# A change to a kernel

A Trainium2 kernel in Tile for eight cores. Each change is traced through the code before it is run; then its result is given, and at the end why.

## The inputs

From the reference program:

~~~python
D_MODEL = 1024
BATCH = 1
SEQ = 1024
DEPTH = 1
H_A = 4
DK_A = 128
DV_A = 128
W_A = H_A * DV_A
CONV_W = 4
CHUNK = 64
H_B = 4
R_KV = 128
DV_B = 128
W_B = H_B * DV_B
H_IDX = 8
D_IDX = 64
TOPK_MAX = 256
Q_BLOCK = 128
N_BUCKETS = 32
MAX_EXACT = 16
MAX_DIST = 128
EPS = 1e-6
SPLITS = (3 * W_A, W_A, H_A, H_A, H_B * R_KV, R_KV, W_B, H_IDX * D_IDX, D_IDX, H_IDX)
SPLIT_OFFSETS = (3072 // 2, 2048, 2052, 2056, 2568, 2696, 3208, 3720, 3784)
D_IN = 3792
kernel_name = 'hybrid_gdn_dsa_parallel_heads'
_drawn_inputs = setup_float32
def setup_float32(seed: int = 0) -> dict:
    key = jax.random.key(0)
    ks = jax.random.split(key, 16)
    nrm = jax.random.normal
    x = nrm(ks[0], (BATCH, SEQ, D_MODEL), jnp.float32)
    c = nrm(ks[1], (BATCH, D_MODEL), jnp.float32)
    w_ada = nrm(ks[2], (DEPTH, D_MODEL, 3 * D_MODEL), jnp.float32) * (0.5 * D_MODEL ** -0.5)
    b_ada = 0.01 * nrm(ks[3], (DEPTH, 3 * D_MODEL), jnp.float32)
    g_pre = 1.0 + 0.05 * nrm(ks[4], (DEPTH, D_MODEL), jnp.float32)
    w_in = nrm(ks[5], (DEPTH, D_MODEL, D_IN), jnp.float32) * (D_MODEL ** -0.5)
    conv_w = nrm(ks[6], (DEPTH, CONV_W, 3 * W_A), jnp.float32) * (CONV_W ** -0.5)
    a_log = jnp.log(jax.random.uniform(ks[7], (DEPTH, H_A), jnp.float32, 1.0, 16.0))
    dt = jnp.exp(jax.random.uniform(ks[8], (DEPTH, H_A), jnp.float32, math.log(1e-3), math.log(1e-1)))
    dt_bias = dt + jnp.log(-jnp.expm1(-dt))
    g_gdn = 1.0 + 0.05 * nrm(ks[9], (DEPTH, DV_A), jnp.float32)
    g_kv = 1.0 + 0.05 * nrm(ks[10], (DEPTH, R_KV), jnp.float32)
    w_uv = nrm(ks[11], (DEPTH, H_B, R_KV, DV_B), jnp.float32) * (R_KV ** -0.5)
    rel_bias = 0.5 * nrm(ks[12], (N_BUCKETS, H_B), jnp.float32)
    w_out = nrm(ks[13], (DEPTH, W_A + W_B, D_MODEL), jnp.float32) * ((W_A + W_B) ** -0.5)
    g_post = 1.0 + 0.05 * nrm(ks[14], (DEPTH, D_MODEL), jnp.float32)
    return {'x': x, 'c': c, 'w_ada': w_ada, 'b_ada': b_ada, 'g_pre': g_pre, 'w_in': w_in,
            'conv_w': conv_w, 'a_log': a_log, 'dt_bias': dt_bias, 'g_gdn': g_gdn, 'g_kv': g_kv,
            'w_uv': w_uv, 'rel_bias': rel_bias, 'w_out': w_out, 'g_post': g_post}
def setup_float32(seed=0):
    import zlib
    import numpy as np
    out = dict(_drawn_inputs(seed))
    spreads = {}
    factors = {'b_ada': 4.551, 'g_gdn': 3.967, 'g_kv': 7.648, 'rel_bias': 4.409, 'g_post': 3.984}
    for name, (base, spread) in spreads.items():
        noise = np.random.default_rng([zlib.crc32(name.encode()), seed]).standard_normal(out[name].shape)
        drawn = base * np.exp(spread * noise) if base else spread * noise
        out[name] = __import__('jax').numpy.asarray(drawn.astype(out[name].dtype))
    for name, factor in factors.items():
        out[name] = (out[name] * factor).astype(out[name].dtype)
    return out
def setup_inputs():
    return {k: jnp.asarray(v).astype(jnp.bfloat16) for k, v in setup_float32(0).items()}
~~~

## The kernel

This version passes the check below. Parts that the changes do not touch are left out, as marked.

~~~python
import math
import numpy as np
import ml_dtypes
import concourse.bass as bass
import concourse.tile as tile
from concourse import mybir
from concourse.replica_groups import get_cc_xor_peer_info
from concourse.kernels.custom_comms.mesh import tile_mesh_allgather_device, tile_mesh_alltoall_device
F = mybir.dt.float32
B = mybir.dt.bfloat16
A = mybir.AluOpType
AF = mybir.ActivationFunctionType
X = mybir.AxisListType.X
GROUPS = [list(range(8))]
EPS = 1e-6
NB = 11
BIG = 1.0e30
def input_shard_spec():
    return {
        "w_ada": (None, None, ("core_a", "core_b", "hbm")),
        "b_ada": (None, ("core_a", "core_b", "hbm")),
    }
def _bucket_onehot():
    d = 1023 - np.arange(2048)
    n = np.maximum(d, 0)
    nf = np.maximum(n, 1).astype(np.float32)
    large = 16 + (np.log(nf / np.float32(16)) / np.float32(math.log(128 / 16)) * np.float32(16)).astype(np.int32)
    large = np.minimum(large, 31)
    b = np.where(n < 16, n, large)
    oh = np.zeros((32, 2048), np.float32)
    oh[b, np.arange(2048)] = (d >= 0)
    return oh
def _consts():
# ... lines 34 to 40 left out
    for b in (1, 2, 4, 8, 16, 32, 64):
        cols.append(((c // (2 * b) == r // (2 * b)) & (c // b % 2 == 1) & (r // b % 2 == 0)) * (-1.0 if b == 1 else 1.0))
    b = 1
    cols.append(((c // (2 * b) == r // (2 * b)) & (r // b % 2 == 1) & (c // b % 2 == 0)) * -1.0)
# ... lines 45 to 48 left out
def kernel(tc, ins, outs):
    nc = tc.nc
    V, S, G, PE, SP = nc.vector, nc.scalar, nc.gpsimd, nc.tensor, nc.sync
# ... lines 52 to 60 left out
    cap_d = nc.inline_tensor(np.stack([cap, flag], 1), name="rowcap")
    w = 0.49 * 2.0 ** -np.arange(1, NB + 1)
    i9 = np.concatenate([np.arange(9), np.stack([-w, w], 1).reshape(-1)])
    i9 = np.tile(i9.astype(np.float32)[None, :], (128, 1))
    i9_d = nc.inline_tensor(i9, name="iota9")
    pid = SP.partition_id()
    with (
# ... lines 68 to 70 left out
        tc.tile_pool(name="dr", bufs=1, space=bass.MemoryType.DRAM) as dr,
        tc.manual_schedule(engines={mybir.EngineType.SP, mybir.EngineType.PE, mybir.EngineType.Activation, mybir.EngineType.DVE, mybir.EngineType.Pool}),
    ):
        def st(shape, dt, name, tag=None):
            return sb.tile(shape, dt, name=name, tag=tag or name)
        def wt(shape, dt, name, bufs=2, tag=None):
            return wk.tile(shape, dt, name=name, tag=tag or name, bufs=bufs)
        def pa(name, shape=(128, 512), dt=F):
            return ps.tile(list(shape), dt, name=name, tag="pa", bufs=2)
        def pb(name, shape=(128, 1024), dt=F):
            return ps.tile(list(shape), dt, name=name, tag="pb", bufs=2)
        def pc(name, shape=(128, 512), dt=F):
            return ps.tile(list(shape), dt, name=name, tag="pc", bufs=2)
        def after(inst, *deps):
            for d in deps:
                tc.add_manual_dep(inst.ins, d.ins.name, mybir.DependencyInfo(mybir.DependencyClass.Sync, mybir.DependencyReason.DATA), reason="load order")
            return inst
        def behind(dep, inst):
            tc.add_manual_dep(inst.ins, dep.ins.name, mybir.DependencyInfo(mybir.DependencyClass.NoSync, mybir.DependencyReason.DATA), reason="issue order")
            return inst
        def mm(o, l, r, start=True, stop=True, **kw):
            return PE.matmul(o, l, r, start=start, stop=stop, **kw)
        def bc(ap, shape):
            return ap.broadcast_to(shape)
        warm = st([128, 1], F, "warm")
        V.memset(warm[:], 0.0)
        rows = st([64, 128], B, "rows")
        cb = st([128, 18, 128], B, "cb")
        cbv = cb_d[:].rearrange("p (m c) -> p m c", c=128)
        SP.dma_start(out=rows[0:8, :], in_=ins["c"].rearrange("o (k p) -> (o k) p", p=128))
        S.dma_start(out=cb[:, 0, :], in_=cbv[:, 0, :])
        wada = st([128, 8, 384], B, "wada", tag="u6")
        SP.dma_start(out=wada[:], in_=ins["w_ada"][0].rearrange("(k p) c -> p k c", p=128))
        S.activation(out=warm[:], in_=warm[:], func=AF.Silu)
        bada = st([1, 384], B, "bada")
        SP.dma_start(out=bada[:], in_=ins["b_ada"][:, :])
        xr = st([128, 1024], B, "xr")
        SP.dma_start(out=xr[:], in_=ins["x"][0][bass.ds(pid * 128, 128), :])
        xh = st([3, 1024], B, "xh")
        hoff = (pid * 128 + 1021) % 1024
        SP.dma_start(out=xh[:], in_=ins["x"][0][bass.ds(hoff, 3), :])
        SP.dma_start(out=rows[8:16, :], in_=ins["g_pre"].rearrange("o (k p) -> (o k) p", p=128))
        SP.dma_start(out=rows[16:64, :], in_=ins["conv_w"][0].rearrange("j (t p) -> (j t) p", p=128))
        capt = st([128, 2], F, "capt")
        SP.dma_start(out=capt[:], in_=cap_d[bass.ds(pid * 128, 128), :])
        gkv = st([128, 128], B, "gkv")
        SP.dma_start(out=gkv[:], in_=ins["g_kv"].broadcast_to([128, 128]))
        ohw = st([32, 1152], B, "ohw", tag="smask")
        SP.dma_start(out=ohw[:], in_=oh_d[:, bass.ds(896 - pid * 128, 1152)])
        relb = st([32, 4], B, "relb")
        SP.dma_start(out=relb[:], in_=ins["rel_bias"][:, :])
        ident = cb[:, 0, :]
        MS, MI, ML = cb[:, 4, :], cb[:, 5, :], cb[:, 6, :]
# ... lines 124 to 131 left out
        def rsqrt(o, ms, n):
            G.tensor_tensor(out=o, in0=ms, in1=nhalf[0:ms.shape[0], 0:n], op=A.pow)
        pt = ps.tile([128, 64], B, name="rowsT", tag="pa", bufs=2)
        PE.transpose(pt[:, 0:8], rows[0:8, :], ident[0:8, 0:8])
        cgw = st([128, 64], F, "cgw")
        V.tensor_copy(out=cgw[:, 0:8], in_=pt[:, 0:8])
        cs = st([128, 8], F, "cs")
        S.activation(out=cs[:], in_=cgw[:, 0:8], func=AF.Silu)
        chl = st([128, 8, 2], B, "chl")
        V.tensor_copy(out=chl[:, :, 0], in_=cs[:])
        V.tensor_tensor(out=chl[:, :, 1], in0=cs[:], in1=chl[:, :, 0], op=A.subtract)
        pm = pa("pm")
        for i in range(3):
            for k in range(8):
# ... lines 146 to 148 left out
        ss = st([128, 1], F, "ss")
        S.activation(out=junk[:], in_=xr[:], func=AF.Square, accum_out=ss[:])
        V.tensor_scalar(out=ss[:], in0=ss[:], scalar1=1.0 / 1024, scalar2=EPS, op0=A.mult, op1=A.add)
        rstd = st([128, 1], F, "rstd")
# ... lines 153 to 162 left out
        ssh = st([3, 1], F, "ssh")
        S.activation(out=junk[0:3, :], in_=xh[:], func=AF.Square, accum_out=ssh[:])
        fsb = st([4, 1152], B, "fsb", tag="KC")
        V.tensor_scalar(out=ssh[:], in0=ssh[:], scalar1=1.0 / 1024, scalar2=EPS, op0=A.mult, op1=A.add)
# ... lines 167 to 170 left out
        V.tensor_copy(out=rhi[:], in_=rstd[:])
        rlo = st([128, 1], F, "rlo")
        V.tensor_tensor(out=rlo[:], in0=rstd[:], in1=rhi[:], op=A.subtract)
# ... lines 174 to 176 left out
        V.tensor_scalar(out=dhi[:], in0=ident, scalar1=rstd[:], scalar2=None, op0=A.mult)
        i_dlo = V.tensor_scalar(out=dlo[:], in0=ident, scalar1=rlo[:], scalar2=None, op0=A.mult)
        V.tensor_scalar(out=dh3[:], in0=cb[0:3, 0, 0:4], scalar1=rsth[:], scalar2=None, op0=A.mult)
        ptc = ps.tile([128, 64], B, name="convT", tag="pa", bufs=2)
        PE.transpose(ptc[:], rows[:], ident[0:64, 0:64])
        V.tensor_copy(out=cgw[:, 8:64], in_=ptc[:, 8:64])
        diag = st([128, 48, 128], B, "diag", tag="dg12")
        def mkdiag(i):
            e = V if i < 32 else G
            i = 12 * (i % 4) + (i // 4 + 4) % 12
            return e.tensor_scalar(out=diag[:, i, :], in0=ident, scalar1=cgw[:, 16 + i:17 + i], scalar2=None, op0=A.mult)
        V.scalar_tensor_tensor(out=gsc[:], in0=mflat[:, 8:16], scalar=1.0, in1=cgw[:, 8:16], op0=A.add, op1=A.mult)
        after(SP.dma_start(out=wI[:, :, 512:584], in_=w_in[:, :, 3720:3792]), i_mod)
        SP.dma_start(out=wI[:, :, 584:592], in_=w_in[:, :, 2048:2056])
        tri = st([128, 128], F, "tri")
        SP.dma_start(out=tri[:], in_=tri_d[:, :])
        dtb = st([128, 4], B, "dtb")
        SP.dma_start(out=dtb[:], in_=ins["dt_bias"].broadcast_to([128, 4]))
        alog = st([128, 4], B, "alog")
        SP.dma_start(out=alog[:], in_=ins["a_log"].broadcast_to([128, 4]))
        SP.dma_start(out=wG[:, :, 512:1024], in_=w_in[:, :, 512:1024])
        SP.dma_start(out=wI[:, :, 0:512], in_=w_in[:, :, 3208:3720])
        SP.dma_start(out=cb[:, 1:18, :], in_=cbv[:, 1:18, :])
# ... lines 200 to 203 left out
        for k in range(8):
            if k % 4 < 2:
                pxs.append((pb if k < 4 else pa)("px", (128, 256)))
            o = pxs[2 * (k // 4) + k % 2][:, k % 4 // 2 * 128:k % 4 // 2 * 128 + 128]
            mm(o, xr[:, k * 128:k * 128 + 128], dhi[:], True, False)
# ... lines 209 to 212 left out
        def hrow(k):
            src = pxs[2 * (k // 4) + k % 2][:, k % 4 // 2 * 128:k % 4 // 2 * 128 + 128]
            if k % 2 == 0:
                V.tensor_scalar(out=h32[:, k, :], in0=src, scalar1=gsc[:, k:k + 1], scalar2=mflat[:, k:k + 1], op0=A.mult, op1=A.add)
            else:
                S.activation(out=h32[:, k, :], in_=src, func=AF.Identity, scale=gsc[:, k:k + 1], bias=mflat[:, k:k + 1])
        def hhl(k):
            S.copy(out=hhi[:, k - 1:k + 1, 4:132], in_=h32[:, k - 1:k + 1, :])
            V.tensor_tensor(out=hlo[:, k - 1:k + 1, :], in0=h32[:, k - 1:k + 1, :], in1=hhi[:, k - 1:k + 1, 4:132], op=A.subtract)
        for k in (0, 1, 2, 3):
# ... lines 223 to 231 left out
        G.tensor_copy(out=wik2[:, :, 0:64], in_=wI[:, :, 512:576])
        i_wik = G.tensor_copy(out=wik2[:, :, 64:128], in_=wI[:, :, 512:576])
        def qdiags():
            for t in range(4):
                G.tensor_tensor(out=diag[:].rearrange("p (j t) c -> p j t c", j=4)[:, :, t, :], in0=bc(ident[:, None, :], [128, 4, 128]), in1=bc(cgw[:, 16:64].rearrange("p (j t) -> p j t", j=4)[:, :, t:t + 1], [128, 4, 128]), op=A.mult)
        hh = st([128, 8, 4], F, "hh")
        V.tensor_tensor(out=hh[:], in0=pxh[:, 0:32].rearrange("p (k t) -> p k t", t=4), in1=bc(gsc[:, :, None], [128, 8, 4]), op=A.mult)
        V.tensor_tensor(out=hh[:], in0=hh[:], in1=bc(mflat[:, 0:8, None], [128, 8, 4]), op=A.add)
        V.memset(hhi[:, :, 0:1], 0.0)
        V.tensor_scalar(out=hhi[:, :, 1:4], in0=hh[:, :, 0:3], scalar1=capt[:, 1:2], scalar2=None, op0=A.mult)
        for i in range(16):
            mkdiag(i)
        S.activation(out=warm[:], in_=warm[:], func=AF.Exp)
        payi = st([128, 128], B, "payi")
        payc = st([128, 256], B, "payc")
# ... lines 247 to 257 left out
        for i in range(3):
            pf = (pa, pb, pb)[i]("pf")
            mm(pf[0:4, 0:384], relb[:], ohw[:, 384 * i:384 * i + 384], True, True)
            pfs.append(pf)
        hiT = st([128, 128], B, "hiT")
        S.copy(out=hiT[:], in_=pik[:, 0:128])
        ba = st([128, 8], F, "ba")
        V.tensor_copy(out=ba[:], in_=piw[:, 8:16])
        V.tensor_copy(out=payi[0:64, :], in_=hiT[0:64, :])
        i_payi = V.tensor_tensor(out=payi[64:128, :], in0=pik[64:128, 0:128], in1=hiT[64:128, :], op=A.subtract)
        after(SP.dma_start(out=wG[:, :, 1024:1536], in_=w_in[:, :, 1024:1536]), i_payi)
        SP.dma_start(out=wG[:, :, 0:512], in_=w_in[:, :, 0:512])
        KI = st([128, 8, 128], B, "KI")
        tile_mesh_allgather_device(tc, KI[:], payi[:], "R p f -> S p R f", replica_groups=GROUPS)
        SP.dma_start(out=wR[:, :, 1032:1160], in_=w_in[:, :, 2568:2696])
        SP.dma_start(out=wR[:, :, 520:1032], in_=w_in[:, :, 2056:2568])
        caus = st([128, 1024], B, "caus")
        SP.dma_start(out=caus[:], in_=ca_d[:, bass.ds(896 - pid * 128, 1024)])
        iota9 = st([128, 9 + 2 * NB], F, "iota9")
        SP.dma_start(out=iota9[:], in_=i9_d[:, :])
        za = st([128, 4], F, "za")
        V.tensor_tensor(out=za[:], in0=ba[:, 4:8], in1=dtb[:], op=A.add)
        zab = st([128, 4], F, "zab")
        V.tensor_reduce(out=zab[:], in_=za[:, :, None], axis=X, op=A.max, apply_absolute_value=True)
        iw = st([128, 8], F, "iw")
        V.tensor_scalar(out=iw[:], in0=piw[:, 0:8], scalar1=float(8 ** -0.5 * 64 ** -0.5), scalar2=None, op0=A.mult)
        for i in range(16, 24):
            mkdiag(i)
        ea = st([128, 4], F, "ea")
        for i in range(3):
            pf = pfs[i]
            S.copy(out=fsb[:, 384 * i:384 * i + 384], in_=pf[0:4, 0:384])
        S.activation(out=ea[:], in_=alog[:], func=AF.Exp)
        S.activation(out=zab[:], in_=zab[:], func=AF.Exp, scale=-1.0)
        btan = st([128, 4], F, "btan")
        S.activation(out=btan[:], in_=ba[:, 0:4], func=AF.Exp, scale=-1.0)
        S.activation(out=zab[:], in_=zab[:], func=AF.Ln, bias=1.0)
        S.activation(out=warm[:], in_=warm[:], func=AF.Silu)
        V.scalar_tensor_tensor(out=za[:], in0=za[:], scalar=0.0, in1=zab[:], op0=A.max, op1=A.add)
        gg = st([128, 4], F, "gg")
        V.scalar_tensor_tensor(out=gg[:], in0=za[:], scalar=-1.0, in1=ea[:], op0=A.mult, op1=A.mult)
        beta = st([128, 4], F, "beta")
        V.tensor_scalar(out=btan[:], in0=btan[:], scalar1=1.0, scalar2=None, op0=A.add)
# ... lines 301 to 304 left out
        def proj(sl):
            if sl % 4 == 0:
                pus[0] = pb("pu")
            tt = (sl + 4) % 12
            o = pus[0][:, 256 * (sl % 4):256 * (sl % 4) + 132]
            for k in range(8):
                mm(o, wG[:, k, 128 * tt:128 * tt + 128], hhi[:, k, :], k == 0, k == 7)
            if sl % 4 == 3:
                (S.copy if sl > 3 else V.tensor_copy)(out=uT[:, sl - 3:sl + 1, :], in_=pus[0][:].rearrange("p (t c) -> p t c", c=256)[:, :, 0:132])
        def conv(sl):
            if sl % 4 == 0:
                pus[1] = pb("pcv")
            for j in range(4):
                mm(pus[1][:, 128 * (sl % 4):128 * (sl % 4) + 128], uT[:, sl, 1 + j:129 + j], diag[:, 12 * j + (sl + 4) % 12, :], j == 0, j == 3)
            if sl % 4 == 3:
                S.activation(out=y[:, sl - 3:sl + 1, :].rearrange("p a b -> p (a b)"), in_=pus[1][:, 0:512], func=AF.Silu)
        iqh = st([128, 512], B, "iqh")
        iql = st([128, 512], B, "iql")
        Q1 = st([128, 2, 2, 256], B, "Q1")
        Q2 = st([128, 2, 2, 256], B, "Q2")
        def rsq2(o, ms):
            G.tensor_scalar(out=o, in0=ms, scalar1=EPS, scalar2=None, op0=A.add)
            rsqrt(o, o, ms.shape[1])
        def iqmm(u):
            piq = pc("piq")
            for t in range(2):
                for k in range(8):
                    w = wI[:, k, 256 * u + 128 * t:256 * u + 128 * t + 128]
                    mm(piq[:, 128 * t:128 * t + 128], w, hhi[:, k, 4:132], k == 0, False)
                    mm(piq[:, 128 * t:128 * t + 128], w, hlo[:, k, :], False, k == 7)
            return piq
        def iqsplit(u, piq):
            S.copy(out=iqh[:, 256 * u:256 * u + 256], in_=piq[:, 0:256])
            V.tensor_tensor(out=iql[:, 256 * u:256 * u + 256], in0=piq[:, 0:256], in1=iqh[:, 256 * u:256 * u + 256], op=A.subtract)
        def iqstack(u):
            sel = pb("sel")
            cs_ = slice(256 * u, 256 * u + 256)
            mm(sel[:, 0:256], cb[:, 16, :], iqh[:, cs_])
            mm(sel[:, 256:512], cb[:, 17, :], iqh[:, cs_])
            mm(sel[:, 512:768], cb[:, 16, :], iql[:, cs_])
            mm(sel[:, 768:1024], cb[:, 17, :], iql[:, cs_])
            S.copy(out=Q1[:, u, :, :].rearrange("p a b -> p (a b)"), in_=sel[:, 0:512])
            V.tensor_copy(out=Q2[:, u, :, :].rearrange("p a b -> p (a b)"), in_=sel[:, 512:1024])
        acct = st([128, 1024], F, "acct", tag="gp")
        ups = {}
        r2 = st([128, 2, 1024], F, "r2", tag="wI")
        def umm(i):
            t, c = i // 2, i % 2
            pp2 = ups[i] = pb("pe")
            tl = slice(128 * (t % 2), 128 * (t % 2) + 128)
            for o in range(2):
                po = pp2[:, 512 * o:512 * o + 512]
                mm(po, Q1[:, t // 2, o, tl], KI[:, 4 * c:4 * c + 4, :], True, False)
                mm(po, Q2[:, t // 2, o, tl], KI[:, 4 * c:4 * c + 4, :], False, True)
        def urelu(i):
            r = ups[i, "r"] = (wt([128, 1024], F, "relu", 2)[:] if i % 2 else r2[:, i // 2 % 2, :])
            S.activation(out=r, in_=ups[i][:], func=AF.Relu)
        def uadd(i, o):
            t, c = i // 2, i % 2
            r, a, h = ups[i, "r"], acct[:, 512 * c:512 * c + 512], 2 * t + o
            if h == 0:
                V.tensor_scalar(out=a, in0=r[:, 0:512], scalar1=iw[:, 0:1], scalar2=None, op0=A.mult)
            else:
                V.scalar_tensor_tensor(out=a, in0=r[:, 512 * o:512 * o + 512], scalar=iw[:, h:h + 1], in1=a, op0=A.mult, op1=A.add)
        def uadds(i):
            for o in range(2):
                uadd(i, o)
                uadd(i + 1, o)
        def uhalf(i):
            umm(i)
            urelu(i)
        for sl in range(4):
            proj(sl)
        for i in range(24, 32):
            mkdiag(i)
        ssq = st([128, 8], F, "ssq")
        rqk = st([128, 8], F, "rqk")
        fac = st([128, 5, 4], F, "fac")
        qkb = st([128, 3, 4, 128], B, "qkb")
        kv = st([128, 4, 256], B, "kv")
        kg = st([128, 4, 128], B, "kg")
        dg = st([128, 4, 128], B, "dg")
        T3 = st([128, 3, 4, 128], B, "T3")
        junk3 = st([128, 128], B, "junk3")
        def norms(y0, c0):
            for i in range(4):
                if i < 2 or y0 == 8:
                    S.activation(out=junk2[:], in_=y[:, y0 + i, :], func=AF.Square, accum_out=ssq[:, c0 + i:c0 + i + 1])
                else:
                    V.tensor_tensor_reduce(out=junk3[:], in0=y[:, y0 + i, :], in1=y[:, y0 + i, :], scale=1.0, scalar=0.0, op0=A.mult, op1=A.add, accum_out=ssq[:, c0 + i:c0 + i + 1])
            rsq2(rqk[:, c0:c0 + 4], ssq[:, c0:c0 + 4])
        def flip(i, e):
            ptt = pa("ptt", (128, 4, 128), B)
            for h in range(4):
                PE.transpose(ptt[:, h, :], qkb[:, i, h, :], ident)
            (S.copy if e == "S" else V.tensor_copy)(out=T3[:, i, :, :], in_=ptt[:])
        iqsplit(0, iqmm(0))
        for sl in range(4):
            conv(sl)
        norms(0, 4)
        pg = pa("pg")
        for h in range(4):
            mm(pg[:, 128 * h:128 * h + 128], bc(gg[:, h:h + 1], [128, 128]), tri[:], True, True)
        pgc = pa("pgc")
        mm(pgc[:, 0:4], tri[:], gg[:], True, True)
        iqstack(0)
        piq1 = iqmm(1)
        gc = st([128, 8], F, "gc")
        V.tensor_copy(out=gc[:, 0:4], in_=pgc[:, 0:4])
        V.tensor_copy(out=gc[:, 4:8], in_=pg[:].rearrange("p (h j) -> p h j", h=4)[:, :, 127])
        d1 = wt([128, 4, 128], F, "d1", 1, tag="tht")
        V.tensor_tensor(out=d1[:], in0=pg[:].rearrange("p (h j) -> p h j", h=4), in1=bc(gc[:, 0:4, None], [128, 4, 128]), op=A.subtract)
        ngc = st([128, 8], F, "ngc")
        V.tensor_tensor(out=ngc[:, 0:4], in0=gc[:, 4:8], in1=gc[:, 0:4], op=A.subtract)
        egl = st([128, 8], F, "egl")
        S.activation(out=egl[:], in_=gc[:], func=AF.Exp)
        S.copy(out=iqh[:, 256:512], in_=piq1[:, 0:256])
        S.activation(out=d1[:], in_=d1[:], func=AF.Abs)
        e1 = st([128, 4, 128], B, "e1")
        S.activation(out=e1[:], in_=d1[:], func=AF.Exp, scale=-1.0)
        ekg = st([128, 4], F, "ekg")
        S.activation(out=ekg[:], in_=ngc[:, 0:4], func=AF.Exp)
        V.tensor_tensor(out=fac[:, 1, :], in0=rqk[:, 4:8], in1=beta[:], op=A.mult)
        for h in range(4):
            V.tensor_scalar(out=qkb[:, 1, h, :], in0=y[:, h, :], scalar1=rqk[:, 4 + h:5 + h], scalar2=None, op0=A.mult)
        for h in range(4):
            V.tensor_scalar(out=qkb[:, 2, h, :], in0=y[:, h, :], scalar1=fac[:, 1, h:h + 1], scalar2=None, op0=A.mult)
        V.tensor_tensor(out=iql[:, 256:512], in0=piq1[:, 0:256], in1=iqh[:, 256:512], op=A.subtract)
        umm(0)
# ... lines 434 to 437 left out
        G.tensor_copy(out=ghl[:, 0, :], in_=mflat[:, 16:24])
        G.tensor_tensor(out=ghl[:, 1, :], in0=mflat[:, 16:24], in1=ghl[:, 0, :], op=A.subtract)
        gp = st([128, 1024], F, "gp", tag="h32")
        gdr = dr.tile([8, 128], F, name="gdr")
        grow = st([8, 128], F, "grow", tag="xh")
        def gates():
            pgt = pb("pgt")
            for j in range(2):
                mm(pgt[0:8, 0:128], ghl[:, j, :], ident, j == 0, j == 1)
            S.copy(out=grow[:], in_=pgt[0:8, 0:128])
            SP.dma_start(out=gdr[:], in_=grow[:])
            ga = gdr[:]
            SP.dma_start(out=gp[:], in_=bass.AP(ga.tensor, ga.offset, [[0, 128], [1, 1024]]))
        EU = st([128, 4, 256], B, "EU")
        EL = st([128, 4, 128], B, "EL")
        EY = st([128, 4, 128], B, "EY")
# ... lines 454 to 456 left out
        G.tensor_tensor(out=EU[:, :, 0:128], in0=e1[:], in1=bc(cb[:, 4, None, :], [128, 4, 128]), op=A.mult)
        pl = pa("pl")
        for h in range(4):
            mm(pl[:, 128 * h:128 * h + 128], T3[:, 2, h, :], T3[:, 1, h, :])
        pu1 = pa("pu1")
        for h in range(4):
            mm(pu1[:, 128 * h:128 * h + 128], T3[:, 1, h, :], T3[:, 2, h, :])
        urelu(0)
        S.activation(out=warm[:], in_=warm[:], func=AF.Silu)
        umm(1)
        Tms, Yms = [], []
        UA = st([128, 4, 256], B, "UA")
# ... lines 469 to 472 left out
        V.tensor_tensor(out=T4, in0=fourh(pl), in1=EL[:], op=A.mult)
        V.tensor_tensor(out=Um[:, 0, :, :], in0=fourh(pu1), in1=E0[:], op=A.mult)
        V.tensor_tensor(out=T4, in0=T4, in1=idb, op=A.add)
# ... lines 476 to 478 left out
        V.tensor_tensor(out=Y4, in0=fourh(pu1), in1=EY[:], op=A.mult)
        G.tensor_tensor(out=Y4, in0=Y4, in1=idb, op=A.add)
# ... lines 481 to 487 left out
        V.tensor_tensor(out=UA[:, :, 0:128], in0=pu1[:].rearrange("p (h c) -> p h c", h=4), in1=EU[:, :, 0:128], op=A.mult)
        V.tensor_tensor(out=fac[:, 2, :], in0=fac[:, 1, :], in1=egl[:, 0:4], op=A.mult)
        V.tensor_tensor(out=fac[:, 3, :], in0=rqk[:, 4:8], in1=ekg[:], op=A.mult)
        for lv in range(1, 6):
            (V if lv < 3 else G).tensor_tensor(out=Um[:, lv, :, :], in0=UA[:, :, 0:128], in1=bc(cb[:, 8 + lv, None, :], [128, 4, 128]), op=A.mult)
        dgl = st([128, 4, 128], B, "dgl")
        def gscale(o, i_, f):
            G.tensor_tensor(out=o, in0=i_, in1=bc(f[:, :, None], [128, 4, 128]), op=A.mult)
        def attnmask():
            G.tensor_tensor(out=EU[:, :, 128:256], in0=e1[:], in1=bc(MI[:, None, :], [128, 4, 128]), op=A.mult)
        KC = st([128, 8, 256], B, "KC")
        bias = st([128, 4, 1024], B, "bias")
        fdr = dr.tile([4, 1152], B, name="fdr")
# ... lines 501 to 504 left out
        def ckv1():
            pck = pb("pck")
            for k in range(8):
                mm(pck[:, 0:128], hhi[:, k, 4:132], wR[:, k, 1032:1160], k == 0, k == 7)
            S.activation(out=junk2[:], in_=pck[:, 0:128], func=AF.Square, scale=float(128 ** -0.5), accum_out=ckss[:])
            S.copy(out=ckraw[:], in_=pck[:, 0:128])
            rsq2(ckr[:], ckss[:])
        def ckv2():
            V.scalar_tensor_tensor(out=payc[:, 0:128], in0=ckraw[:], scalar=ckr[:], in1=gkv[:], op0=A.mult, op1=A.mult)
            pct = ps.tile([128, 128], B, name="pct", tag="pb", bufs=2)
            PE.transpose(pct[:], payc[:, 0:128], ident)
            S.copy(out=payc[:, 128:256], in_=pct[:])
            tile_mesh_allgather_device(tc, KC[:], payc[:], "R p f -> S p R f", replica_groups=GROUPS)
        def moreloads():
            SP.dma_start(out=fdr[:], in_=fsb[:])
            SP.dma_start(out=bias[:], in_=bass.AP(fap.tensor, fap.offset, [[1, 128], [1152, 4], [1, 1024]]))
            SP.dma_start(out=wR[:, :, 0:512], in_=w_in[:, :, 1536:2048])
            SP.dma_start(out=wR[:, :, 1160:1672], in_=w_in[:, :, 2696:3208])
            SP.dma_start(out=ggdn[:], in_=ins["g_gdn"].broadcast_to([128, 128]))
            SP.dma_start(out=gpost[:], in_=ins["g_post"].broadcast_to([128, 1024]))
            SP.dma_start(out=wuv[:], in_=ins["w_uv"][0].rearrange("h r d -> r h d"))
        ggdn = st([128, 128], B, "ggdn")
        gpost = st([128, 1024], B, "gpost")
        wuv = st([128, 4, 128], B, "wuv")
        qbT = st([128, 512], B, "qbT")
        pqs = {}
        def qb(t):
            if t == 0:
                pqs[0] = pb("pqb")
            for k in range(8):
                mm(pqs[0][:, 128 * t:128 * t + 128], wR[:, k, 520 + 128 * t:648 + 128 * t], hhi[:, k, 4:132], k == 0, k == 7)
            if t == 3:
                S.mul(out=qbT[:], in_=pqs[0][:, 0:512], mul=float(128 ** -0.5))
        zA = st([128, 4, 128], F, "za_")
        zB = st([128, 4, 128], F, "zb_")
        def zproj(j, part):
            c0 = (0, 1160)[j]
            if part == 0:
                pqs[1] = (pb, pa)[j]("pz", (128, 512))
            o = pqs[1][:]
            for k in range(2 * part, 2 * part + 2):
                mm(o, hhi[:, k, 4:132], wR[:, k, c0:c0 + 512], k == 0, k == 7)
        def qprep():
            ptt = pa("ptt", (128, 4, 128), B)
            for h in range(4):
                PE.transpose(ptt[:, h, :], y[:, 8 + h, :], ident)
            S.copy(out=T3[:, 0, :, :], in_=ptt[:])
        def attn():
            pua = pa("pua")
            for h in range(4):
                mm(pua[:, 128 * h:128 * h + 128], T3[:, 1, h, :], T3[:, 0, h, :])
            S.copy(out=qkb[:, 1, :, :], in_=pua[:].rearrange("p (h c) -> p h c", h=4))
            G.tensor_tensor(out=UA[:, :, 128:256], in0=qkb[:, 1, :, :], in1=EU[:, :, 128:256], op=A.mult)
        QT = st([128, 4, 128], B, "QT")
        def qread():
            pq = pc("pq")
            for h in range(4):
                o = pq[:, 128 * h:128 * h + 128]
                mm(o, y[:, 8 + h, :], dg[:, h, :], True, False)
                mm(o, wn[:, h, :], UA[:, h, 128:256], False, True)
            S.copy(out=QT[:].rearrange("p a b -> p (a b)"), in_=pq[:])
        def kvprep():
            gscale(kv[:, :, 128:256], y[:, 4:8, :], beta[:])
        def dgprep():
            gscale(kg[:], y[:, 0:4, :], fac[:, 3, :])
            gscale(kv[:, :, 0:128], y[:, 0:4, :], fac[:, 2, :])
        wout = st([128, 8, 1024], B, "wout", tag="wG")
        wov = ins["w_out"][0].rearrange("(k p) c -> p k c", p=128)
        R = st([128, 4], F, "R")
        rec = st([128, 1], F, "rec")
        sbf = st([128, 1024], B, "sbf", tag="sbf")
        sshf = st([128, 1024], F, "sshf", tag="sshf")
        cnt = st([128, 1], F, "cnt")
        smask = st([128, 1024], B, "smask", tag="smask")
        mids = [0.0]
        def rowmax():
            for c in range(2):
                V.tensor_reduce(out=R[:, c:c + 1], in_=acct[:, 512 * c:512 * c + 512], axis=X, op=A.max, apply_absolute_value=True)
            V.tensor_tensor(out=R[:, 2:3], in0=R[:, 0:1], in1=R[:, 1:2], op=A.max)
            V.tensor_scalar(out=R[:, 3:4], in0=R[:, 2:3], scalar1=1e-30, scalar2=1.0 / 0.49, op0=A.max, op1=A.mult)
            V.reciprocal(rec[:], R[:, 3:4])
            V.scalar_tensor_tensor(out=sbf[:], in0=acct[:], scalar=rec[:], in1=caus[:], op0=A.mult, op1=A.add)
        def shift():
            G.tensor_tensor(out=sshf[:], in0=acct[:], in1=bc(R[:, 2:3], [128, 1024]), op=A.add)
            G.tensor_tensor(out=sshf[:], in0=sshf[:], in1=caus[:], op=A.add)
        def bisect(i):
            mid = mids[0]
            V.tensor_scalar(out=junk[:], in0=sbf[:], scalar1=mid if i == 0 else mid[:], scalar2=-256.5, op0=A.is_ge, op1=A.add, accum_out=cnt[:])
            st_ = iota9[:, 9 + 2 * i:11 + 2 * i]
            if i < NB - 1:
                if i > 0:
                    ab = wt([128, 2], F, "ab")
                    V.tensor_tensor(out=ab[:], in0=bc(mid[:], [128, 2]), in1=st_, op=A.add)
                else:
                    ab = st_
                lo_, hi_ = ab[:, 0:1], ab[:, 1:2]
            else:
                ab = wt([128, 2], F, "ab")
                V.tensor_tensor(out=ab[:, 1:2], in0=mid[:], in1=iota9[:, 9 + 2 * i - 1:10 + 2 * i - 1], op=A.add)
                lo_, hi_ = mid[:], ab[:, 1:2]
            m2 = wt([128, 1], F, "mid")
            V.tensor_scalar(out=m2[:], in0=cnt[:], scalar1=lo_, scalar2=hi_, op0=A.max, op1=A.min)
            mids[0] = m2
        def topfinish():
            hi = mids[0]
            V.tensor_scalar(out=junk[:], in0=sbf[:], scalar1=hi[:], scalar2=0.0, op0=A.is_ge, op1=A.add, accum_out=cnt[:])
            top = st([128, 9], F, "top")
            cand = st([128, 1024], F, "cand", tag="gp")
            V.scalar_tensor_tensor(out=cand[:], in0=sbf[:], scalar=hi[:], in1=sshf[:], op0=A.is_lt, op1=A.mult)
            V.max(out=top[:, 1:9], in_=cand[:])
            V.tensor_scalar(out=top[:, 0:1], in0=top[:, 1:2], scalar1=float(1.0 + 2.0 ** -23), scalar2=None, op0=A.mult)
            m = st([128, 1], F, "m")
            V.tensor_scalar(out=m[:], in0=cnt[:], scalar1=-1.0, scalar2=256.0, op0=A.mult, op1=A.add)
            V.tensor_scalar(out=m[:], in0=m[:], scalar1=8.0, scalar2=0.0, op0=A.min, op1=A.max)
            thr = st([128, 1], F, "thr")
            sel9 = st([128, 9], F, "sel9")
            V.scalar_tensor_tensor(out=sel9[:], in0=iota9[:, 0:9], scalar=m[:], in1=top[:], op0=A.is_equal, op1=A.mult, accum_out=thr[:])
            V.tensor_scalar(out=thr[:], in0=thr[:], scalar1=capt[:, 0:1], scalar2=-1e29, op0=A.min, op1=A.max)
            V.tensor_scalar(out=smask[:], in0=sshf[:], scalar1=thr[:], scalar2=-BIG, op0=A.is_lt, op1=A.mult)
        L = lambda f, *a: (lambda: f(*a))
        fills = [
# ... lines 626 to 628 left out
            [L(proj, 6), L(proj, 7), L(gates)], [L(conv, 4), L(conv, 5), L(conv, 6), L(conv, 7), L(kvprep), L(shift), L(gscale, dg[:], idb, egl[:, 0:4])],
            [L(bisect, 0), L(qb, 0)], [L(ckv2), L(qb, 1)],
            [L(bisect, 1), L(qb, 2)], [],
        ]
        pend = [None, None]
        for lv in range(6):
            for g in range(2):
                pp = (pa, pc)[g]("pp", (128, 256))
                for h in range(2):
                    mm(pp[:, 128 * h:128 * h + 128], Um[:, lv, 2 * g + h, :], Tms[g][:, h, :])
# ... lines 639 to 643 left out
            for g in range(2):
                pk = (pa, pc)[g]
                Tm, Ym, Pm = Tms[g], Yms[g], pend[g]
                if lv < 5:
                    T2 = wt([128, 2, 128], B, "Tm", 4)
                    pt2 = pk("pt2", (128, 256))
                    for h in range(2):
                        o = pt2[:, 128 * h:128 * h + 128]
                        mm(o, ident, Tm[:, h, :], True, False)
                        mm(o, Ym[:, h, :], Pm[:, h, :], False, True)
                    S.copy(out=T2[:].rearrange("p a b -> p (a b)"), in_=pt2[:])
                    Tms[g] = T2
                Y2 = wt([128, 2, 128], B, "Ym", 4)
                py = pk("py", (128, 256))
                for h in range(2):
                    o = py[:, 128 * h:128 * h + 128]
                    mm(o, ident, Ym[:, h, :], True, False)
                    mm(o, Pm[:, h, :], Ym[:, h, :], False, True)
                S.copy(out=Y2[:].rearrange("p a b -> p (a b)"), in_=py[:])
                Yms[g] = Y2
            for f in fills[2 * lv + 1]:
# ... lines 665 to 667 left out
        for g in range(2):
            pw = pa("pw")
            for hh_ in range(2):
                mm(pw[:, 256 * hh_:256 * hh_ + 256], Yms[g][:, hh_, :], kv[:, 2 * g + hh_, :])
            pv = pw[:].rearrange("p (h c) -> p h c", h=2)
            S.mul(out=wn[:, 2 * g:2 * g + 2, :], in_=pv[:, :, 0:128], mul=-1.0)
            S.copy(out=uu[:, 2 * g:2 * g + 2, :], in_=pv[:, :, 128:256])
        qb(3)
        bisect(2)
        bisect(3)
        sA = st([128, 8, 192], B, "sA")
        pMt = pa("pMt")
        for h in range(4):
            o = pMt[:, 128 * h:128 * h + 128]
            mm(o, ident, dgl[:, h, :], True, False)
            mm(o, wn[:, h, :], kg[:, h, :], False, True)
        pB = pa("pB")
        for h in range(4):
            mm(pB[:, 128 * h:128 * h + 128], kg[:, h, :], uu[:, h, :])
        sA2 = sA[:].rearrange("p (h t) c -> p h t c", t=2)
        S.copy(out=sA2[:, :, :, 0:128], in_=bc(pMt[:].rearrange("p (h c) -> p h c", h=4)[:, :, None, :], [128, 4, 2, 128]))
        S.copy(out=sA[:, :, 128:192], in_=pB[:].rearrange("p (d c) -> p d c", d=8))
        rA = st([128, 8, 192], B, "rA")
        tile_mesh_alltoall_device(tc, rA[:], sA[:], replica_groups=GROUPS)
        G.tensor_tensor(out=gp[:], in0=gp[:], in1=gpost[:], op=A.mult)
        for sl in range(8, 12):
            proj(sl)
        for i in range(4):
            zproj(0, i)
        lgs = {}
        def logits(h, cs=(0, 1)):
            if 0 in cs:
                lgs[h] = pb("lg")
            lg = lgs[h]
            for c in cs:
                o = lg[:, 512 * c:512 * c + 512]
                mm(o, qbT[:, 128 * h:128 * h + 128], KC[:, 4 * c:4 * c + 4, 128:256], True, False)
                mm(o, cb[:, 15, :], bias[:, h, 512 * c:512 * c + 512], False, True)
        sS = st([128, 8, 64], B, "sS")
        V.memset(sS[:, 0, :], 0.0)
        bisect(4)
        i_sc = S.copy(out=sS[:, 1, :], in_=rA[:, 0, 128:192])
        S.activation(out=zA[:].rearrange("p a b -> p (a b)"), in_=pqs[1][:], func=AF.Silu)
        G.tensor_tensor(out=zA[:], in0=zA[:], in1=bc(ggdn[:, None, :], [128, 4, 128]), op=A.mult)
        after(SP.dma_start(out=wout[:, 0:4, :], in_=wov[:, 0:4, :]), i_sc)
        for n in range(1, 7):
            pS = pc("pS")
            mm(pS[:, 0:64], ident, rA[:, n, 128:192], True, False)
            mm(pS[:, 0:64], rA[:, n, 0:128], sS[:, n, :], False, True)
            S.copy(out=sS[:, n + 1, :], in_=pS[:, 0:64])
            if n < 5:
                conv(n + 7)
                zproj(1, n - 1)
        rS = st([128, 8, 64], B, "rS")
        tile_mesh_alltoall_device(tc, rS[:], sS[:], replica_groups=GROUPS)
        qprep()
        sq = st([128, 4, 128], B, "sq", tag="sq")
        G.tensor_tensor(out=sq[:], in0=T3[:, 0, :, :], in1=T3[:, 0, :, :], op=A.mult)
        S.activation(out=zB[:].rearrange("p a b -> p (a b)"), in_=pqs[1][:], func=AF.Silu)
        logits(0, [0])
        attn()
        logits(0, [1])
        logits(1)
        pn = pa("pn")
        for h in range(4):
            mm(pn[:, h:h + 1], sq[:, h, :], ones[:, 0:1])
        S.activation(out=warm[:], in_=warm[:], func=AF.Exp)
        S.copy(out=ssq[:, 0:4], in_=pn[:, 0:4])
        rsq2(rqk[:, 0:4], ssq[:, 0:4])
        G.tensor_scalar(out=fac[:, 0, :], in0=rqk[:, 0:4], scalar1=float(128 ** -0.5), scalar2=None, op0=A.mult)
        G.tensor_tensor(out=fac[:, 4, :], in0=fac[:, 0, :], in1=fac[:, 0, :], op=A.mult)
        for i in range(5, NB):
            bisect(i)
        topfinish()
        rmx = st([128, 4], F, "rmx")
        nrm = st([128, 4], F, "nrm")
        rsm = st([128, 4], F, "rsm")
        rin = st([128, 4], F, "rin")
        ob = st([128, 8, 128], B, "ob")
        oT = st([128, 512], B, "oT")
        oTT = st([128, 8, 128], B, "oTT")
        PTs = wt([128, 2, 8, 128], B, "PTs", 2, tag="relu")
        PX = [wt([128, 2, 1024], B, "PX0", 2, tag="relu"), st([128, 2, 1024], B, "PX1", tag="gp")]
        PT3 = st([128, 8, 128], B, "PT3", tag="sbf")
        jms = st([128, 4, 1024], F, "jms", tag="wR")
        def rowmx(h):
            jm = jms[:, h, :]
            V.tensor_tensor_reduce(out=jm, in0=lgs[h][:], in1=smask[:], scale=-1.0, scalar=2.0 * BIG, op0=A.add, op1=A.min, accum_out=nrm[:, h:h + 1])
        def softmax(h):
            jm = jms[:, h, :]
            S.activation(out=PX[h // 2][:, h % 2, :], in_=jm, func=AF.Exp, scale=-1.0, bias=nrm[:, h:h + 1], accum_out=rsm[:, h:h + 1])
        def flipP(h):
            P, PT = PX[h // 2][:, h % 2, :], (PT3[:] if h == 3 else PTs[:, h % 2, :, :])
            ptp = pc("ptp", (128, 8, 128), B)
            for n in range(8):
                PE.transpose(ptp[:, n, :], P[:, 128 * n:128 * n + 128], ident)
            (S.copy if h == 2 else V.tensor_copy)(out=PT, in_=ptp[:])
        def av(h):
            PT = PT3[:] if h == 3 else PTs[:, h % 2, :, :]
            po2 = (pb if h == 1 else pa)("po2", (128, 256))
            for n in range(8):
                mm(po2[:, 0:128], KC[:, n, 0:128], PT[:, n, :], n == 0, n == 7)
            (S.copy if h > 0 else V.tensor_copy)(out=oT[:, 128 * h:128 * h + 128], in_=po2[:, 0:128])
            V.reciprocal(rin[:, h:h + 1], rsm[:, h:h + 1])
            lgs[h] = po2
        def uv(h):
            po2 = lgs[h]
            mm(po2[:, 128:256], oT[:, 128 * h:128 * h + 128], wuv[:, h, :])
            V.scalar_tensor_tensor(out=ob[:, 4 + h, :], in0=po2[:, 128:256], scalar=rin[:, h:h + 1], in1=zB[:, h, :], op0=A.mult, op1=A.mult)
        def delta():
            po_ = pa("po_")[:]
            for h in range(4):
                o = po_[:, 128 * h:128 * h + 128]
                mm(o, UA[:, h, 128:256], uu[:, h, :], True, False)
                i_po = mm(o, QT[:, h, :], rS[:, 2 * h:2 * h + 2, :], False, True)
            after(SP.dma_start(out=wout[:, 4:8, :], in_=wov[:, 4:8, :]), i_po)
            lgs["o"] = po_
        def delta0():
            po_ = lgs["o"]
            so = wt([128, 4, 128], F, "d1", 1, tag="tht")
            S.activation(out=so[:].rearrange("p a b -> p (a b)"), in_=po_, func=AF.Square, scale=float(128 ** -0.5))
            lgs["s"] = so
        def delta1():
            V.tensor_reduce(out=oss[:], in_=lgs["s"][:], axis=X, op=A.add)
            G.tensor_tensor(out=oss[:], in0=oss[:], in1=fac[:, 4, :], op=A.mult)
            rsq2(ors[:], oss[:])
            G.tensor_tensor(out=ors[:], in0=ors[:], in1=fac[:, 0, :], op=A.mult)
        def delta2():
            po_ = lgs["o"]
            for h in range(4):
                V.scalar_tensor_tensor(out=ob[:, h, :], in0=po_[:, 128 * h:128 * h + 128], scalar=ors[:, h:h + 1], in1=zA[:, h, :], op0=A.mult, op1=A.mult)
        def flipO(k0, n):
            ptt = pc("ptt2", (128, n, 128), B)
            for k in range(n):
                PE.transpose(ptt[:, k, :], ob[:, k0 + k, :], ident)
            (S.copy if n > 1 else V.tensor_copy)(out=oTT[:, k0:k0 + n, :], in_=ptt[:])
        pmx = []
        def mix(c, ks):
            if len(pmx) <= c:
                pmx.append(pb("pmx%d" % c)[:, 0:512])
            for k in ks:
                mm(pmx[c], oTT[:, k, :], wout[:, k, 512 * c:512 * c + 512], k == 0, k == 7)
        oss = st([128, 4], F, "oss")
        ors = st([128, 4], F, "ors")
        rowmx(0)
        softmax(0)
        logits(2)
        qread()
        rowmx(1)
        logits(3)
        delta()
        softmax(1)
        delta0()
        rowmx(2)
        rowmx(3)
        delta1()
        softmax(2)
        flipP(0)
        flipP(1)
        softmax(3)
        av(0)
        flipP(2)
        uv(0)
        av(1)
        delta2()
        flipP(3)
        av(2)
        uv(1)
        flipO(0, 4)
        av(3)
        flipO(4, 1)
        uv(2)
        mix(0, range(4))
        flipO(5, 1)
        uv(3)
        mix(1, range(4))
        flipO(6, 1)
        flipO(7, 1)
        for c in range(2):
            mix(c, range(4, 8))
        spans = [(1, 2), (2, 4), (4, 8)]
        tags = [("u6", "gp"), ("uT", "Q1"), ("dg12", "wI")]
        land = [[st([128, b_ - a_, 512], B, "land%d%d" % (g, c), tag=tags[g][c]) for c in range(2)] for g, (a_, b_) in enumerate(spans)]
        for g in range(3):
            for c in range(2):
                G.memset(land[g][c][:], 0.0)
        mss = st([128, 4], F, "mss")
        mg = st([128, 1024], F, "mg", tag="sshf")
        mgate = lambda c: V.tensor_tensor(out=mg[:, 512 * c:512 * c + 512], in0=pmx[c], in1=gp[:, 512 * c:512 * c + 512], op=A.mult)
        for c in range(2):
            S.activation(out=junk[:, 0:512], in_=pmx[c], func=AF.Square, scale=1.0 / 32, accum_out=mss[:, c:c + 1])
        mgate(0)
        V.tensor_scalar(out=mss[:, 2:3], in0=mss[:, 0:1], scalar1=mss[:, 1:2], scalar2=EPS, op0=A.add, op1=A.add)
        mrs = st([128, 1], F, "mrs")
        rsqrt(mrs[:], mss[:, 2:3], 1)
        mgate(1)
        ov = out[0].rearrange("(r p) d -> p r d", p=128)
        fbs = [st([128, 512], B, "fb%d" % c) for c in range(2)]
        cols = [slice(0, 512), slice(512, 1024)]
        for c in range(2):
            n = (256, 512)[c]
            for q in range(0, 512, n):
                V.scalar_tensor_tensor(out=fbs[c][:, q:q + n], in0=mg[:, 512 * c + q:512 * c + q + n], scalar=mrs[:], in1=xr[:, 512 * c + q:512 * c + q + n], op0=A.mult, op1=A.add)
        with tc.collective(replica_groups=GROUPS, shared_outs=[t[:] for ts in land for t in ts], sems=6) as cc:
            for arm in tc.SwitchCoreId([mybir.EngineType.Pool], n=128):
                r = arm.logical % 8
                if r:
                    g = (r > 1) + (r > 3)
                    to = get_cc_xor_peer_info(arm.logical, r, node_id_4=arm.node_id_4)
                    for c in range(2):
                        for q in range(0, 512, (256, 512)[c]):
                            cc.remote_dma(land[g][c][:, r - spans[g][0], q:q + (256, 512)[c]], fbs[c][:, q:q + (256, 512)[c]], remote_sem=cc.sems[2 * g + c], pid=to.peer_pid, routing_id=to.peer_routing_id, dma_engine_mask=to.peer_dma_mask)
                else:
                    cc.wait_entry_barrier(synchronizes=[])
                    inc = [get_cc_xor_peer_info(arm.logical + q, q, node_id_4=arm.node_id_4).peer_dma_mask.bit_count() for q in range(8)]
                    for g, (a_, b_) in enumerate(spans):
                        for c in range(2):
                            cc.wait_inc(cc.sems[2 * g + c], (2, 1)[c] * sum(inc[a_:b_]), acquire=[land[g][c][:]])
        for c in range(2):
            (S if c else SP).dma_start(out=ov[:, 0, cols[c]], in_=fbs[c][:])
        for g, (a_, b_) in enumerate(spans):
            for c in range(2):
                (S if c else SP).dma_start(out=ov[:, a_:b_, cols[c]], in_=land[g][c][:])
~~~

## The check

Each version is built for the chip and then run in the instruction-level simulator with its race detector on. The run must end, and the outputs must be finite and agree with the reference within bounds. A version can fail by a data race, a semaphore race, a deadlock, NaN or inf, wrong values, a read of memory that it has not written, or a refusal by the build. The simulator fills memory that was never written with NaN and refuses most reads of bytes that still belong to an earlier tile. Tile gives a tile its slot at its first write; tiles of one tag take their slots in the order in which the code first writes them, while other ready work may be reordered; a deadlock over slots is found when the kernel is built.

## Change 1, to the kernel above

~~~diff
--- before.py
+++ after.py
@@ -548,7 +548,7 @@
             ptt = pa("ptt", (128, 4, 128), B)
             for h in range(4):
                 PE.transpose(ptt[:, h, :], y[:, 8 + h, :], ident)
-            S.copy(out=T3[:, 0, :, :], in_=ptt[:])
+            V.tensor_copy(out=T3[:, 0, :, :], in_=ptt[:])
         def attn():
             pua = pa("pua")
             for h in range(4):
@@ -718,27 +718,23 @@
             if n < 5:
                 conv(n + 7)
                 zproj(1, n - 1)
+            if n == 4:
+                S.activation(out=zB[:].rearrange("p a b -> p (a b)"), in_=pqs[1][:], func=AF.Silu)
         rS = st([128, 8, 64], B, "rS")
         tile_mesh_alltoall_device(tc, rS[:], sS[:], replica_groups=GROUPS)
+        S.activation(out=warm[:], in_=warm[:], func=AF.Exp)
+        for i in range(5, NB):
+            bisect(i)
+        topfinish()
         qprep()
         sq = st([128, 4, 128], B, "sq", tag="sq")
         G.tensor_tensor(out=sq[:], in0=T3[:, 0, :, :], in1=T3[:, 0, :, :], op=A.mult)
-        S.activation(out=zB[:].rearrange("p a b -> p (a b)"), in_=pqs[1][:], func=AF.Silu)
-        logits(0, [0])
+        logits(0)
         attn()
-        logits(0, [1])
         logits(1)
         pn = pa("pn")
         for h in range(4):
             mm(pn[:, h:h + 1], sq[:, h, :], ones[:, 0:1])
-        S.activation(out=warm[:], in_=warm[:], func=AF.Exp)
-        S.copy(out=ssq[:, 0:4], in_=pn[:, 0:4])
-        rsq2(rqk[:, 0:4], ssq[:, 0:4])
-        G.tensor_scalar(out=fac[:, 0, :], in0=rqk[:, 0:4], scalar1=float(128 ** -0.5), scalar2=None, op0=A.mult)
-        G.tensor_tensor(out=fac[:, 4, :], in0=fac[:, 0, :], in1=fac[:, 0, :], op=A.mult)
-        for i in range(5, NB):
-            bisect(i)
-        topfinish()
         rmx = st([128, 4], F, "rmx")
         nrm = st([128, 4], F, "nrm")
         rsm = st([128, 4], F, "rsm")
@@ -764,7 +760,7 @@
             (S.copy if h == 2 else V.tensor_copy)(out=PT, in_=ptp[:])
         def av(h):
             PT = PT3[:] if h == 3 else PTs[:, h % 2, :, :]
-            po2 = (pb if h == 1 else pa)("po2", (128, 256))
+            po2 = (pb if h & 1 else pa)("po2", (128, 256))
             for n in range(8):
                 mm(po2[:, 0:128], KC[:, n, 0:128], PT[:, n, :], n == 0, n == 7)
             (S.copy if h > 0 else V.tensor_copy)(out=oT[:, 128 * h:128 * h + 128], in_=po2[:, 0:128])
@@ -806,45 +802,55 @@
             if len(pmx) <= c:
                 pmx.append(pb("pmx%d" % c)[:, 0:512])
             for k in ks:
-                mm(pmx[c], oTT[:, k, :], wout[:, k, 512 * c:512 * c + 512], k == 0, k == 7)
+                mm(pmx[c], oTT[:, k, :], wout[:, k, 512 * c:512 * c + 512], k == 4, k == 3)
         oss = st([128, 4], F, "oss")
         ors = st([128, 4], F, "ors")
         rowmx(0)
         softmax(0)
+        S.copy(out=ssq[:, 0:4], in_=pn[:, 0:4])
+        rsq2(rqk[:, 0:4], ssq[:, 0:4])
+        G.tensor_scalar(out=fac[:, 0, :], in0=rqk[:, 0:4], scalar1=float(128 ** -0.5), scalar2=None, op0=A.mult)
+        G.tensor_tensor(out=fac[:, 4, :], in0=fac[:, 0, :], in1=fac[:, 0, :], op=A.mult)
         logits(2)
-        qread()
         rowmx(1)
-        logits(3)
-        delta()
         softmax(1)
-        delta0()
         rowmx(2)
-        rowmx(3)
-        delta1()
         softmax(2)
         flipP(0)
+        logits(3)
+        rowmx(3)
+        qread()
         flipP(1)
+        av(0)
+        delta()
         softmax(3)
-        av(0)
+        delta0()
         flipP(2)
         uv(0)
+        delta1()
         av(1)
-        delta2()
         flipP(3)
         av(2)
         uv(1)
+        av(3)
+        uv(2)
+        flipO(4, 1)
+        flipO(5, 1)
+        mix(0, [4])
+        mix(1, [4])
+        uv(3)
+        mix(0, [5])
+        flipO(6, 1)
+        mix(1, [5])
+        flipO(7, 1)
+        mix(0, [6])
+        delta2()
+        mix(1, [6])
+        mix(0, [7])
+        mix(1, [7])
         flipO(0, 4)
-        av(3)
-        flipO(4, 1)
-        uv(2)
         mix(0, range(4))
-        flipO(5, 1)
-        uv(3)
         mix(1, range(4))
-        flipO(6, 1)
-        flipO(7, 1)
-        for c in range(2):
-            mix(c, range(4, 8))
         spans = [(1, 2), (2, 4), (4, 8)]
         tags = [("u6", "gp"), ("uT", "Q1"), ("dg12", "wI")]
         land = [[st([128, b_ - a_, 512], B, "land%d%d" % (g, c), tag=tags[g][c]) for c in range(2)] for g, (a_, b_) in enumerate(spans)]
~~~

### Trace

1. The hunks, in the diff's order.
 - `qprep`: the evacuation of `ptt` (tag "pa") into `T3[:, 0]` moves from ScalarE to VectorE.
 - State scan: the Silu of `pqs[1]` (tag "pa") into `zB` moves to `if n == 4`.
 - After the second all-to-all: the Exp on `warm`, `bisect(5..10)` and `topfinish()` move ahead of `qprep`; `logits(0)` becomes one call; the `ssq`/`rqk`/`fac` chain moves down.
 - `av`: `h & 1` puts `po2` of heads 1 and 3 in tag "pb"; before, only head 1 was there.
 - `mix`: start becomes `k == 4`, stop `k == 3`.
 - Tail: after `softmax(0)` the `pn` copy and `fac` chain appear; `logits(3)`, `qread`, `delta`, `av`, `uv`, `flipO` and `mix` are reordered, with `mix` on k = 4..7 before k = 0..3.

2. `V.tensor_copy(out=T3[:, 0, :, :], in_=ptt[:])`: bf16 PSUM into bf16 SBUF, 128 x 512 elements on both sides. A VectorE read of PSUM in any dtype is legal, by the Trainium skill's PSUM page. Tile tracks the accesses, and `attn` and `sq` read `T3[:, 0]` later. Closed.

3. Is `pz` complete when the Silu at n = 4 reads it? `zproj(1, n - 1)` runs for n = 1, 2, 3, 4, so parts 0..3, k = 0..7, with stop at k = 7 in part 3. The `if` stands after that call in the same trip. The earlier Silu into `zA` has already read the other `pz`, before `pqs[1]` was rebound at n = 1. `zB` is first read in `uv`. Closed by the order within trip n = 4.

4. The moved `bisect`/`topfinish` block needs `sbf`, `sshf`, `cnt`, `iota9` and `capt`. `sbf` and `sshf` come from `rowmax` and `shift`; `shift` is in the printed fills. `mids[0]` has been advanced by `bisect(4)`. `cand` has tag "gp", the slot of `acct`, whose last reads shown are in `rowmax` and `shift`, well before. `PX1`, the next tile of that tag, is first written in `softmax(2)`. `smask` is written before `rowmx(0)`. No order is broken here.

5. Tag "pa", two slots. First writes from `qprep` on: `ptt` (a), `pua` (b), `pn` (a), `po2(0)` (b), `po_` (a), `po2(2)` (b).
 - `pua` is freed by the copy in `attn`.
 - `pn` now lives until `S.copy(out=ssq[:, 0:4], in_=pn[:, 0:4])`, which stands after `softmax(0)` and before `av(0)` and `delta`. That copy needs only the `pn` matmuls.
 - `po2(2)` needs `uv(0)`, written before `av(2)`.
 With `av(3)` gone from this tag, nothing asks for the slot of `po_` before `delta2`. Closed.

6. Tag "pc", two slots: `flipP(0)`, `pq`, `flipP(1)`, `flipP(2)`, `flipP(3)`, then the four single `ptt2` tiles and the four-wide one. Each is evacuated inside the function that fills it. `flipP(2)` overwrites `PTs[:, 0]`, read by `av(0)` earlier on TensorE; `flipP(3)` writes `PT3`, whose tag "sbf" was last read in `topfinish`. On VectorE, `rowmx(3)` comes after the copy of `flipP(0)` and before that of `flipP(1)`; on TensorE, `logits(3)` stands between the same two. That cycle question closes: `logits(3)` waits only for `rowmx(1)`.

7. Late `fac`: `fac[:, 0]` and `fac[:, 4]` are read in `delta1`, and written on GpSimd after `softmax(0)`. The writer precedes. Closed.

8. `mix` flags: per c, the calls are [4], [5], [6], [7], then 0..3. start is set only on k = 4, the first one issued, and stop on k = 3, the last. Each `pmx` is a whole "pb" tile of 4 KiB per partition, two banks, so the start on one c does not clear the bits of the other. `flipO(4..7, 1)` reads `ob[:, 4..7]`, written by `uv(0..3)`; each `flipO` precedes its `mix` and follows its `uv`. The sum is the same apart from rounding. Closed.

9. Tag "pb", two slots of two banks. `ps` tiles of this tag in order of first write, from the logits on:
 - lg0 in slot 0, lg1 in slot 1.
 - lg2 in slot 0, after `rowmx(0)`.
 - lg3 in slot 1, after `rowmx(1)`.
 - `po2(1)` in slot 0, after `rowmx(2)`.
 - `po2(3)` in slot 1, after `rowmx(3)`. This is new: `(pb if h & 1 else pa)("po2", (128, 256))` with h = 3.
 - `pmx0`, then `pmx1`.

10. When does each `po2` die? `lgs[h] = po2` keeps it for `uv(h)`, which does `mm(po2[:, 128:256], oT[...], wuv[:, h, :])` and then a VectorE read of `po2[:, 128:256]`. So `po2(1)` ends with `uv(1)` and `po2(3)` with `uv(3)`.

11. The tail as written: `av(2)`, `uv(1)`, `av(3)`, `uv(2)`, `flipO(4, 1)`, `flipO(5, 1)`, `mix(0, [4])`, `mix(1, [4])`, `uv(3)`. At `mix(0, [4])`, `pmx0` takes slot 0, freed by `uv(1)`. At `mix(1, [4])`, `pmx.append(pb("pmx%d" % c)[:, 0:512])` makes `pmx1`, and its first write, the k = 4 matmul, needs a slot. Slot 0 holds `pmx0`, which lives until the `S.activation` and `mgate` reads after the whole tail. Slot 1 holds `po2(3)`, which lives until `uv(3)`.

12. Can `uv(3)` go first? Its matmul is on TensorE, written after `mix(1, [4])`. `tc.manual_schedule(engines={...})` names PE along with the other four engines, so by its name the written order is the issue order there. The Trainium skill's TensorE page states that MATMULs start and complete in program order; only LDWEIGHTS is pulled ahead. So `mix(1, [4])` waits for the release of `po2(3)`, that release waits for the VectorE read in `uv(3)`, that read waits for the `uv(3)` matmul, and the matmul stands behind `mix(1, [4])`. A cycle.

13. Does the code before the change avoid this? There `po2(3)` was in "pa"; "pb" held `po2(1)`, `pmx0`, `pmx1`, and `uv(1)` came before both `mix` calls. So the old order closes with two slots and the new one does not. Could `pmx0` free a slot instead? It still needs k = 5, 6, 7 and 0..3, all written after `mix(1, [4])`. No.

14. Weighing. The data flow, flags and moved reads close. The one fault is in tag "pb": three live tiles (`po2(3)`, `pmx0`, `pmx1`) for `bufs=2` at `mix(1, [4])`, with the only possible release queued behind the waiter on the same engine. It holds on every schedule that keeps TensorE in written order; only a scheduler that lifted `uv(3)` over the blocked matmul would escape, and the manual schedule speaks against that. The forecast is a deadlock over slots, expected to be found at build.

Verdict before the run: it deadlocks (chance of passing: 5 in 100).

### Result

The version deadlocked.

~~~text
concourse.bass_interp.DeadlockException: Deadlock detected!
Tile pmx1_1502 (needed by I-1503, InstMatmult from kernel.py::92) is waiting for a slot of tag 'pb' of pool 'ps' (bufs=2); all of that tag's slots are held by pmx0_1500, po2_1481.
If the tiles on a line above must be live at the same time, raise bufs= for their tag or give some of them another tag.
Core 0, ins I-1504, InstMatmult from kernel.py::92 deadlocked waiting for instruction I-1503, InstMatmult from kernel.py::92 to start in instruction I-1504
Core 0, ins I-1505, InstTensorScalarPtr from kernel.py::772 deadlocked waiting for instruction I-1504, InstMatmult from kernel.py::92 to complete in instruction I-1505
Core 0, ins I-1506, InstMatmult from kernel.py::92 deadlocked waiting for instruction I-1504, InstMatmult from kernel.py::92 to start in instruction I-1506
Core 0, ins I-1508, InstMatmult from kernel.py::798 deadlocked waiting for instruction I-1506, InstMatmult from kernel.py::92 to start in instruction I-1508
Core 0, ins I-1509, InstTensorCopy from kernel.py::799 deadlocked waiting for instruction I-1508, InstMatmult from kernel.py::798 to complete in instruction I-1509
Core 0, ins I-1509, InstTensorCopy from kernel.py::799 deadlocked waiting for instruction I-1505, InstTensorScalarPtr from kernel.py::772 to start in instruction I-1509
Core 0, ins I-1510, InstMatmult from kernel.py::92 deadlocked waiting for instruction I-1508, InstMatmult from kernel.py::798 to start in instruction I-1510
Core 0, ins I-1512, InstMatmult from kernel.py::798 deadlocked waiting for instruction I-1505, InstTensorScalarPtr from kernel.py::772 to complete in instruction I-1512
Core 0, ins I-1512, InstMatmult from kernel.py::798 deadlocked waiting for instruction I-1508, Ins
~~~

## Trying a fix

Steps 11 and 12 found it: pmx1_1502 is first written by I-1503, the matmul of `mix(1, [4])`; po2_1481 is head 3's `po2`, whose releasing read I-1505 needs I-1504, both of `uv(3)`. The repair issues `uv(3)` before `mix(1, [4])`.

~~~diff
--- before.py
+++ after.py
@@ -838,6 +838,6 @@
         flipO(5, 1)
         mix(0, [4])
+        uv(3)
         mix(1, [4])
-        uv(3)
         mix(0, [5])
         flipO(6, 1)
~~~

The matmul and VectorE read of `uv(3)` depend on `av(3)` and earlier work only, so `po2` of head 3 ends before `pmx1` asks for its slot. `pmx0` keeps the other one, two live tiles for two slots. Tags "pa" and "pc" keep their order, and the moved call adds no bytes. What remains is a later fault that the deadlock hid, in values or in a left-out line; the printed dependencies show none. Chance of passing: 89 in 100.

The patched version passed the check.

The run confirms that `uv(3)` before `mix(1, [4])` ends the deadlock and that no second fault stood behind it; the patched version was not run on a chip. The patch cures the fault and keeps every line of the change. It gives up issuing the k = 4 matmul of c = 1 ahead of `uv(3)`. No other slot cycle shows in the printed tail. `wout[:, 4:8]`, now read first, is still the half loaded after `i_po`.

## Why change 1 failed

The rule, taken from the message and the code: a tile's first write must not precede, on one engine's queue, an instruction that the release of its slot depends on. Before the change `uv(1)` came ahead of both `mix` calls and head 3's `po2` was not in tag "pb", so `pmx0` and `pmx1` could take the two slots that `rowmx(3)` and `uv(1)` had released. With `uv(3)` moved up, k = 4 is still issued first for c = 1, so the start flag stays right.

On a chip. The build stops while the instructions are being ordered, so no program exists and nothing reaches a chip.

The trace in hindsight. Steps 11 and 12 decided it. Step 6 says "`logits(3)` waits only for `rowmx(1)`"; that is the slot wait alone. Its matmuls also stand behind the transposes of `flipP(0)` on TensorE and read `qbT`, `KC` and `bias`; its conclusion of no cycle stands, and the patched version bears it out. Step 12 rested on a guess from the name of `tc.manual_schedule`; the message's wait for the blocked matmul "to start" settles that TensorE kept the written order. Step 4 leaned on left-out fills for where `rowmax` is called.

To carry over. When a reorder or a tag change brings another tile into a two-slot PSUM tag, list the tiles live at each first write, and check that at least one slot has a release that does not itself wait for that first write, whether through data or through a place behind it in an engine's queue.
